# A change to a kernel

A Trainium2 kernel in raw Bass. Each change is traced through the code before it is run; then its result is given, and at the end why.

## The inputs

From the reference program:

~~~python
D_MODEL = 1024
BATCH = 1
SEQ = 512
DEPTH = 2
CHUNK = 64
N_MIXERS = 2
HEAD_SIZE = 64
N_HEADS = D_MODEL // HEAD_SIZE
D_FF = 4 * D_MODEL
CONV_WIDTH = 3
D_DECAY_LORA = 64
D_AAA_LORA = 64
D_MV_LORA = 32
D_GATE_LORA = 160
N_CONV_LAYERS = (DEPTH + 1) // 2
N_RWKV_LAYERS = DEPTH // 2
N_VRES = max(N_RWKV_LAYERS - 1, 0)
N_MOD = 6
NORM_EPS = 1e-6
GN_EPS = 64e-5
N_A_LAYERS = DEPTH // 2
N_B_LAYERS = DEPTH - N_A_LAYERS
GDN_HEADS = 8
GDN_DK = 128
GDN_DV = 128
GDN_KDIM = GDN_HEADS * GDN_DK
GDN_VDIM = GDN_HEADS * GDN_DV
QKV_DIM = 2 * GDN_KDIM + GDN_VDIM
GDN_PROJ_DIM = QKV_DIM + GDN_VDIM + 2 * GDN_HEADS
CONV_WIDTH_2 = 4
SB_HEADS = 8
SB_DH = D_MODEL // SB_HEADS
SB_DIM = SB_HEADS * SB_DH
Q_BLOCK = 128
D_FF_2 = -(-8 * D_MODEL // (3 * 256)) * 256
EPS = 1e-6
_drawn_inputs = setup_inputs
def setup_inputs(seed=0):
    out = dict(first_inputs(seed))
    for name, value in second_inputs(seed + 1).items():
        if name != "x":
            out[name + "_2"] = value
    return out
def setup_inputs(seed=0):
    import zlib
    import numpy as np
    out = dict(_drawn_inputs(seed))
    spreads = {}
    factors = {'rw_w1': 8.0,
     'rw_w2': 8.0,
     'rw_a0': 7.363,
     'rw_a1': 7.137,
     'rw_a2': 7.176,
     'rw_k_k': 2.97,
     'rw_ln_w': 7.011,
     'rw_ln_b': 8.0,
     'attn_norm_2': 5.245,
     'ffn_norm_2': 5.213,
     'gdn_o_gain_2': 8.0,
     'kv_norm_2': 24.507,
     'k_gain_2': 24.186,
     'sb_q_gain_2': 23.656}
    for name, (base, spread) in spreads.items():
        noise = np.random.default_rng([zlib.crc32(name.encode()), seed]).standard_normal(out[name].shape)
        drawn = base * np.exp(spread * noise) if base else spread * noise
        out[name] = __import__('jax').numpy.asarray(drawn.astype(out[name].dtype))
    for name, factor in factors.items():
        out[name] = (out[name] * factor).astype(out[name].dtype)
    return out
~~~

## The kernel

This version passes the check below. Parts that the changes do not touch are left out, as marked.

~~~python
from contextlib import ExitStack
import numpy as np
import concourse.bass as bass
from concourse import mybir
from concourse.alu_op_type import AluOpType as ALU
F32 = mybir.dt.float32
F32R = mybir.dt.float32r
ACT = mybir.ActivationFunctionType
SCRATCH = 4096
P = 128
T = 512
KT = 8
# ... lines 13 to 15 left out
    at = 0
# ... lines 17 to 51 left out
STREAM = {
    "cin": (12, 8, 256), "cout": (4, 8, 256), "m1": (32, 8, 256), "m2": (32, 16, 128),
    "lwa": (1, 8, 256), "lg": (1, 8, 160), "rkv": (12, 8, 256), "wo": (4, 8, 256),
    "gab": (1, 8, 128), "gin": (16, 8, 256), "gout": (4, 8, 256), "kv": (8, 8, 256), "sq": (4, 8, 256),
    "so": (4, 8, 256), "gu": (44, 8, 256), "dn": (32, 11, 128), "ada": (48, 4, 512),
}
def order():
    out = []
    def add(name, a, b):
        out.extend((name, i) for i in range(a, b))
# ... lines 62 to 68 left out
            add("dn", 16 * layer + 8 * g, 16 * layer + 8 * g + 8)
    add("cin", 0, 12)
    add("cout", 0, 4)
    mlp(0)
    for i in range(40):
        out.insert(2 * i + 1, ("ada", 8 + i))
    add("lwa", 0, 1)
    add("lg", 0, 1)
    add("rkv", 0, 12)
    add("wo", 0, 4)
    mlp(1)
    add("gab", 0, 1)
# ... lines 81 to 88 stand in the diff
class Tally:
    def __init__(self, handle):
        self.handle, self.n, self.value, self.final = handle, 0, {}, False
    def up(self, *step):
        self.n += 1
        if not self.final and step in self.value:
            raise ValueError(f"{self.handle.name} {step} counted twice")
        if self.final and self.value.get(step) != self.n:
            raise ValueError(f"{self.handle.name} {step} counted otherwise")
        self.value[step] = self.n
        return self.handle, 1
    def at(self, *step):
        return self.handle, (self.value[step] if self.final else 1)
# ... lines 102 to 124 left out
    def then_inc(self, sem, n):
        return self
# ... lines 127 to 133 left out
    def wait_ge(self, sem, value):
        pass
# ... lines 136 to 138 left out
    def wait_ge(self, sem, value):
        if self.reached.get(sem.name, 0) < value:
            self.reached[sem.name] = value
            self.e.wait_ge(sem, value)
# ... lines 143 to 160 left out
def build(nc, x, cols, tab, w, lo2, out):
    ctx = ExitStack()
    with ctx:
        at = [SCRATCH + 128]
# ... lines 165 to 172 left out
        HH = place("HH", [P, KT, T], F32R)
        HL = place("HL", [P, KT, T], F32R)
# ... lines 175 to 223 left out
        hi, half, out_act = tally("weight_high"), tally("input_high"), tally("out_activated")
# ... lines 225 to 228 left out
        scan_vec, gdn_vec, att_vec = tally("scan_vector"), tally("gdn_vector"), tally("att_vector")
        took, scaled = tally("input_read"), tally("weight_scaled")
# ... lines 231 to 233 left out
        number = {sched[pos]: j for j, pos in enumerate(chunk)}
        def shape(j):
            return STREAM[sched[chunk[j]][0]]
        def runs(name, a, n):
            return [number[name, i] for i in range(a, a + n)]
        J = {"conv_in": runs("cin", 0, 12), "conv_out": runs("cout", 0, 4), "r": runs("rkv", 0, 4),
             "k": runs("rkv", 4, 4), "v": runs("rkv", 8, 4), "wo": runs("wo", 0, 4), "ab": runs("gab", 0, 1),
             "gout": runs("gout", 0, 4), "kk": runs("kv", 0, 4), "vv": runs("kv", 4, 4), "qq": runs("sq", 0, 4),
             "so": runs("so", 0, 4), "lora": runs("lwa", 0, 1) + runs("lg", 0, 1)}
# ... lines 243 to 251 left out
        for tag, js in J.items():
            for n, j in enumerate(js):
# ... lines 254 to 256 left out
                elif tag == "vv":
                    spent[j] = ("vv", 4 * n + 3)
# ... lines 259 to 262 left out
            flush[key] = list(pending)
            for b in pending:
                sml.use(("mod", b), mod, b)
            pending.clear()
        def plan_upto(key, j):
            take[key] = []
            while j < len(chunk) and done[0] <= chunk[j]:
                name, i = sched[done[0]]
                take[key].append(done[0])
                done[0] += 1
                if name == "ada" and i % 2:
                    pending.append(i // 2)
# ... lines 275 to 281 stand in the diff
        turn = [sum(1 for p in range(pos) if p % 3 == pos % 3) for pos in range(len(sched))]
        def landed(pos):
            return s_st[pos % 3], 16 * (turn[pos] + 1)
        def sync_load(e, pos):
            name, i = sched[pos]
            _, kt, c = STREAM[name]
            if pos >= 3:
                before, b = sched[pos - 3]
                if before == "ada":
                    e.wait_ge(*ada.at(b, 3))
                else:
                    e.wait_ge(*lo.at(number[before, b]))
# ... lines 294 to 312 left out
        def scalar_take(e, key):
            for pos in take[key]:
                if sched[pos][0] != "ada":
                    scalar_high(e, number[sched[pos]])
        def vector_take(e, key):
            vector_columns(e, key)
            for pos in take[key]:
# ... lines 320 to 322 left out
                else:
                    if name == "lwa":
                        vector_scale(e, pos)
                    vector_low(e, number[sched[pos]])
# ... lines 327 to 422 left out
            e.tensor_tensor(v, g, g, ALU.mult).then_inc(*norm_vec.up("both", "g2"))
            e.wait_ge(*norm_vec.at("both", "g2"))
            e.tensor_scalar(v, v, 1e-6, None, ALU.add).then_inc(*norm_vec.up("both", "v"))
            yield
            e.wait_ge(*norm_act.at("both", "exp"))
            e.tensor_tensor(t, r, r, ALU.mult).then_inc(*norm_vec.up("both", "r2"))
            e.wait_ge(*norm_vec.at("both", "r2"))
            e.tensor_tensor(t, t, v, ALU.mult).then_inc(*norm_vec.up("both", "r"))
            e.wait_ge(*norm_vec.at("both", "r"))
            e.tensor_scalar(t, t, -0.5, 1.5, ALU.mult, ALU.add).then_inc(*norm_vec.up("both", "s"))
            e.wait_ge(*norm_vec.at("both", "s"))
            e.tensor_tensor(t, t, r, ALU.mult).then_inc(*norm_vec.up("both", "rstd"))
            e.wait_ge(*norm_vec.at("both", "rstd"))
            e.tensor_tensor(v, v, t, ALU.mult).then_inc(*norm_vec.up("both", "root"))
            e.tensor_tensor(r, g, CC[:, b:b + 8], ALU.mult).then_inc(*norm_vec.up("both", "gain"))
# ... lines 438 to 466 left out
        def scalar_rms(e, tag, eps=1e-6):
            e.table("natural_log_exp_and_others")
            e.wait_ge(*norm_mm.at(tag))
            scalar_rsqrt(e, RST[:, :], sml.tile(("rms", tag))[:, :], 1.0 / D, eps, norm_act, tag)
        def vector_rms(e, tag, eps=1e-6):
            e.wait_ge(*norm_act.at(tag, "exp"))
            if tag == "sb":
# ... lines 474 to 481 left out
        def vector_split(e, tag, gcol, bcol, of=None, ks=range(KT)):
            def low(k):
                e.wait_ge(*half.at(tag, k))
                t = tmp.tile(("split", tag, k))
                if bcol:
                    e.scalar_tensor_tensor(out=HL[:, k, :], in0=t, scalar=bcol(k), in1=HH[:, k, :].bitcast(F32),
                                           op0=ALU.add, op1=ALU.subtract).then_inc(*norm_vec.up(tag, "lo", k))
                else:
                    e.tensor_tensor(HL[:, k, :], t, HH[:, k, :].bitcast(F32),
# ... lines 491 to 501 left out
        def read(tag, last, k):
            return took.at(tag, k) if k < KT - 1 else mm.at(*last)
        def scalar_split(e, tag, bcol, free, of=None):
            if free and not of:
                e.wait_ge(*mm.at(*free))
            for k in range(KT):
                e.wait_ge(*norm_vec.at(tag, "t", k))
                if of:
                    e.wait_ge(*read(of, free, k))
                e.activation(HH[:, k, :], tmp.tile(("split", tag, k)), ACT.Identity,
                             bias=bcol(k) if bcol else 0.0).then_inc(*half.up(tag, k))
        def split_high(tag):
            return lambda k: half.at(tag, k)
        def split_low(tag):
            return lambda k: norm_vec.at(tag, "lo", k)
        def tensor_group(e, tag, n, group, k, H, L, high, low):
# ... lines 518 to 521 left out
            if k == 0:
                for m in group:
                    e.wait_ge(*big.free((tag, m)))
            if n == 0:
                e.wait_ge(*high(k))
            for m in group:
                ps, cs = big.tile((tag, m)), slice(P * (m - first), P * (m - first) + P)
                e.matmul(ps[:, :], wh[:, k, cs], H[:, k, :], start=(k == 0), stop=False)
                e.matmul(ps[:, :], wl[:, k, cs], H[:, k, :], start=False, stop=False)
            if n == 0:
                e.wait_ge(*low(k))
            for m in group:
                ps, cs = big.tile((tag, m)), slice(P * (m - first), P * (m - first) + P)
# ... lines 535 to 541 stand in the diff
                tensor_columns(e, ("take", j))
                _, kt, c = shape(j)
                e.wait_ge(*lo.at(j))
                tiles = [n * (c // P) + i for i in range(c // P)]
                for group in ([tiles] if n == 0 else [[m] for m in tiles]):
                    for k in range(0 if n else begun, kt):
                        if norm and n == 0 and k == kt - 1:
                            tensor_rms(e, norm)
                        tensor_group(e, tag, n, group, k, H, L, high, low)
                    if after and hooked:
                        for m in group:
                            after(m)
        def plan_residual(tag, squares):
# ... lines 555 to 561 left out
        def vector_residual(e, tag, gcol, layer, which, then=None):
            for m, ks in residual_turns(tag, then):
                if m % (8 // len(J[tag])) == 0:
                    vector_take(e, ("take", J[tag][m * len(J[tag]) // 8]))
                for k in ks[0]:
                    vector_low_input(e, then, k)
# ... lines 568 to 575 left out
                for k in ks[1]:
                    vector_low_input(e, then, k)
        def vector_low_input(e, tag, k):
            e.wait_ge(*half.at(tag, k))
            e.scalar_tensor_tensor(out=HL[:, k, :], in0=X[:, k, :], scalar=UNSCALED[tag](k),
                                   in1=HH[:, k, :].bitcast(F32), op0=ALU.mult,
                                   op1=ALU.subtract).then_inc(*norm_vec.up(tag, "lo", k))
        UNSCALED = {"ffn0": lambda k: col("ffn_norm", k), "ffn1": lambda k: col("ffn_norm", 8 + k),
                    "kv": lambda k: col("kv_norm", k), "attn1": lambda k: col("attn_norm", 8 + k)}
        def residual_turns(tag, then):
            for m in range(8):
                if not then:
                    yield m, ((), ())
                elif tag in ("gout", "so"):
# ... lines 590 to 592 left out
        def scalar_residual(e, tag, squares, then=None, before=None):
            for m, ks in residual_turns(tag, then):
                if m % (8 // len(J[tag])) == 0:
                    scalar_take(e, ("take", J[tag][m * len(J[tag]) // 8]))
                for k in ks[0]:
                    scalar_high_input(e, then, k, read(tag, (tag, 7), k))
# ... lines 599 to 604 left out
        def scalar_high_input(e, tag, k, free):
            e.wait_ge(*free)
            e.activation(HH[:, k, :], X[:, k, :], ACT.Identity, scale=UNSCALED[tag](k)).then_inc(*half.up(tag, k))
# ... lines 608 to 612 left out
        def plan_conv():
# ... lines 614 to 619 left out
            for n, j in enumerate(J["conv_in"]):
                plan_take(j)
                for m in (2 * n, 2 * n + 1):
                    if m % 6 in (0, 2):
                        big.use(("conv_in", m), out_act, "conv_in", m)
                        tmp.use(("gate", m), out_vec, "u", m + 1)
                    elif m % 6 in (1, 3):
# ... lines 627 to 631 left out
        def conv_high(k):
            return out_act.at("conv_hi", k)
        def conv_low(k):
            return out_vec.at("conv_lo", k)
        def tensor_conv(e):
# ... lines 637 to 639 left out
            tensor_dense(e, "conv_in", HH, HL, split_high("conv"), split_low("conv"))
            tensor_columns(e, ("need", "conv_out"))
            tensor_dense(e, "conv_out", GH, GL, conv_high, conv_low)
        def scalar_conv(e):
# ... lines 644 to 651 left out
            for n, j in enumerate(J["conv_in"]):
                scalar_take(e, ("take", j))
                for m in (2 * n, 2 * n + 1):
                    k = 2 * (m // 6) + m % 2
                    if m % 6 in (0, 2):
                        e.wait_ge(*mm.at("conv_in", m))
                        e.wait_ge(*tmp.free(("gate", m)))
                        e.activation(tmp.tile(("gate", m)), big.tile(("conv_in", m))[:, :],
                                     ACT.Copy).then_inc(*out_act.up("conv_in", m))
                    elif m % 6 in (4, 5):
                        e.wait_ge(*out_vec.at("y", m))
                        e.wait_ge(*mod_mm.at(1))
                        e.activation(GH[:, k, :], CV[:, m % 2, :], ACT.Identity).then_inc(*out_act.up("conv_hi", k))
            scalar_residual(e, "conv_out", "mlp0")
        def vector_conv(e):
# ... lines 667 to 694 left out
            for n, j in enumerate(J["conv_in"]):
                vector_take(e, ("take", j))
                for m in (2 * n, 2 * n + 1):
# ... lines 698 to 701 left out
                    if m % 6 in (1, 3):
                        e.wait_ge(*out_act.at("conv_in", m - 1))
# ... lines 704 to 718 left out
                    elif m % 6 in (4, 5):
# ... lines 720 to 722 left out
                        e.wait_ge(*out_act.at("conv_hi", k))
# ... lines 724 to 737 left out
        def plan_up(tag):
            for n, j in enumerate(J[tag]):
                plan_take(j)
                for m in (2 * n, 2 * n + 1):
                    big.use((tag, m), out_act, tag, "relu", m)
                    tmp.use((tag, m), out_vec, tag, m)
        def up_high(tag):
            return lambda k: out_act.at(tag, "high", k)
        def up_low(tag):
            return lambda k: out_vec.at(tag, k)
        def scalar_up(e, tag, before):
            for n, j in enumerate(J[tag]):
                scalar_take(e, ("take", j))
                for m in (2 * n, 2 * n + 1):
# ... lines 752 to 754 left out
                    e.activation(t, big.tile((tag, m))[:, :], ACT.Relu).then_inc(*out_act.up(tag, "relu", m))
                    e.wait_ge(*out_act.at(tag, "relu", m))
                    e.activation(t, t, ACT.Square).then_inc(*out_act.up(tag, "square", m))
                    e.wait_ge(*out_act.at(tag, "square", m))
                    e.wait_ge(*mm.at(*before))
                    e.activation(GH[:, m, :], t, ACT.Identity).then_inc(*out_act.up(tag, "high", m))
        def vector_up(e, tag):
            for n, j in enumerate(J[tag]):
                vector_take(e, ("take", j))
                for m in (2 * n, 2 * n + 1):
                    e.wait_ge(*out_act.at(tag, "high", m))
# ... lines 766 to 774 left out
        def tensor_mlp(e, a):
            tensor_columns(e, ("need", f"mlp{a}"))
            tensor_rms(e, f"mlp{a}")
            for g in range(2):
                tensor_dense(e, f"up{a}{g}", HH, HL, split_high(f"mlp{a}"), split_low(f"mlp{a}"))
# ... lines 780 to 806 left out
        def gate_high(tag):
            return lambda k: out_act.at(tag, "high", k)
        def gate_low(tag):
            return lambda k: out_vec.at(tag, "low", k)
        def scalar_gate(e, tag, before, norm):
            for n, j in enumerate(J[tag]):
                scalar_take(e, ("take", j))
                if n == 0 and norm:
                    scalar_rms(e, norm)
                t = tmp.tile((tag, n))
                e.wait_ge(*out_vec.at(tag, "scaled", n))
                e.activation(t, t, ACT.Silu).then_inc(*out_act.up(tag, "silu", n))
                e.wait_ge(*out_vec.at(tag, "value", n))
                e.wait_ge(*mm.at(*before))
                e.activation(GH[:, n, :], t, ACT.Identity).then_inc(*out_act.up(tag, "high", n))
        def vector_gate(e, tag, norm):
            for n, j in enumerate(J[tag]):
                vector_take(e, ("take", j))
                if n == 0 and norm:
                    vector_rms(e, norm)
                    e.wait_ge(*norm_vec.at(norm, "rstd"))
# ... lines 828 to 832 left out
                e.wait_ge(*out_act.at(tag, "silu", n))
# ... lines 834 to 838 left out
                e.wait_ge(*out_act.at(tag, "high", n))
# ... lines 840 to 846 left out
        def tensor_swiglu(e, a):
            for g in range(2):
                tensor_dense(e, f"gu{a}{g}", HH, HL, split_high(f"ffn{a}"), split_low(f"ffn{a}"),
                             norm=None if g else f"ffn{a}")
                tensor_dense(e, f"dn{a}{g}", GH, GL, gate_high(f"gu{a}{g}"), gate_low(f"gu{a}{g}"))
        def scalar_swiglu(e, a, before, squares, then):
            for g in range(2):
                scalar_gate(e, f"gu{a}{g}", (f"dn{a}0", 7) if g else before, None if g else f"ffn{a}")
                scalar_residual(e, f"dn{a}{g}", squares if g else None, then if g else None, (f"gu{a}1", 21))
        def vector_swiglu(e, a, then):
            for g in range(2):
                vector_gate(e, f"gu{a}{g}", None if g else f"ffn{a}")
                vector_residual(e, f"dn{a}{g}", None, 0, 0, then if g else None)
# ... lines 860 to 875 left out
        def plan_projections():
# ... lines 877 to 881 left out
            big.use(("lora", 0), out_act, "lora", 1)
            plan_mix("G")
            plan_take(J["lora"][1])
            big.use(("lora", 2), out_act, "lora", 2)
            big.use(("lora", 3), out_act, "lora", 3)
            for tag in "rkv":
                plan_mix(tag)
                for n, j in enumerate(J[tag]):
                    plan_take(j)
                    for m in (2 * n, 2 * n + 1):
                        big.use((tag, m), out_act, tag, m)
# ... lines 893 to 898 left out
        def tensor_lora(e):
# ... lines 900 to 904 left out
            for tag, c0 in (("h", 0), ("d", P)):
                for k in range(KT):
                    e.wait_ge(*norm_vec.at(tag, "lo", k))
                    for part, (a, b) in enumerate(((wh, HH), (wl, HH), (wh, HL))):
# ... lines 909 to 913 left out
                    else:
                        o.then_inc(*took.up(tag, k))
# ... lines 916 to 921 left out
            for k in range(KT):
                e.wait_ge(*half.at("mixG", k))
                for i, c0 in ((2, 0), (3, 32)):
                    ps = big.tile(("lora", i))
                    e.matmul(ps[:, :], wh[:, k, c0:c0 + P], HH[:, k, :], start=(k == 0), stop=False)
                    e.matmul(ps[:, :], wl[:, k, c0:c0 + P], HH[:, k, :], start=False, stop=False)
                e.wait_ge(*norm_vec.at("mixG", "lo", k))
                for i, c0 in ((2, 0), (3, 32)):
                    o = e.matmul(big.tile(("lora", i))[:, :], wh[:, k, c0:c0 + P], HL[:, k, :], start=False,
# ... lines 931 to 933 left out
                if k < KT - 1:
                    o.then_inc(*took.up("G", k))
        def tensor_projections(e):
# ... lines 937 to 941 left out
            for tag in "rkv":
                tensor_dense(e, tag, HH, HL, split_high("mix" + tag), split_low("mix" + tag),
                             lambda m: next(pre) if 1 < m < 2 + AHEAD else None, tag == "v")
            return {("pre", 0): pre}
        def scalar_lora(e, i):
# ... lines 947 to 949 left out
            e.activation(into[r0:r1, :], big.tile((run, bank))[r0:r1, :], fn).then_inc(*out_act.up("lora", i))
        def scalar_projections(e):
# ... lines 952 to 954 left out
            for k in range(KT):
# ... lines 956 to 958 left out
                e.activation(HH[:, k, :], tmp.tile(("ht", k)), ACT.Identity,
                             bias=modcol(1, 0, k)).then_inc(*half.up("h", k))
            for k in range(KT):
                e.wait_ge(*scan_pool.at("diff", k))
                e.wait_ge(*took.at("h", k))
                e.activation(HH[:, k, :], VV[:, k, :], ACT.Identity).then_inc(*half.up("d", k))
# ... lines 965 to 972 left out
            for tag, then in (("r", "k"), ("k", "v"), ("v", None)):
                for n, j in enumerate(J[tag]):
                    scalar_take(e, ("take", j))
                    for m in (2 * n, 2 * n + 1):
# ... lines 977 to 979 left out
                        e.activation(KEPT[tag][:, m, :], big.tile((tag, m))[:, :],
                                     ACT.Copy).then_inc(*out_act.up(tag, m))
# ... lines 982 to 984 left out
        def vector_mix(e, tag, n):
            def low(k):
                e.wait_ge(*half.at("mix" + tag, k))
                e.tensor_tensor(HL[:, k, :], tmp.tile(("split", "mix" + tag, k)), HH[:, k, :].bitcast(F32),
# ... lines 989 to 998 left out
        def vector_projections(e):
# ... lines 1000 to 1003 left out
            def low(k):
                e.wait_ge(*half.at("h", k))
                e.tensor_tensor(HL[:, k, :], HT[:, k, 1:T + 1], HH[:, k, :].bitcast(F32),
# ... lines 1007 to 1014 left out
            for k in range(KT):
                e.wait_ge(*half.at("d", k))
                e.tensor_tensor(HL[:, k, :], VV[:, k, :], HH[:, k, :].bitcast(F32),
# ... lines 1018 to 1042 left out
        st0, j0 = wo0 % 3, number["wo", 0] % 3
# ... lines 1044 to 1179 left out
        def tensor_pre(e, m):
# ... lines 1181 to 1183 left out
            e.wait_ge(*out_act.at("lora", 3))
# ... lines 1185 to 1229 left out
                o = e.matmul(prep_b.tile(("at", m))[rows(hh), 64 * c:64 * c + 64], RI[b][rows(hh), c, 128:192],
                             tb("idk", rows(hh)), start=True, stop=True)
# ... lines 1232 to 1296 left out
            e.activation(RH[b][:, :, 64:128], h64(prep_b.tile(("at", m))[:, :]),
                         ACT.Copy).then_inc(*scan_act.up("at", m))
# ... lines 1299 to 1313 left out
        def vector_pre(e, m):
# ... lines 1315 to 1319 left out
            e.wait_ge(*out_act.at("k", m))
            e.tensor_scalar(T6, KK[:, m, :], col("k_k", m), None, ALU.mult).then_inc(*scan_vec.up("kk", m))
# ... lines 1322 to 1376 left out
            e.tensor_tensor(TT[b][:, :, :], BG[b][:, :, 128:192], over(tb2("up"), 8),
                            ALU.mult).then_inc(*scan_vec.up("t00", m))
# ... lines 1379 to 1387 left out
        def pool_pre(e, m):
# ... lines 1389 to 1395 left out
            e.wait_ge(*scan_vec.at("kk", m))
            e.tensor_tensor(BP[:, :], T6, T5, ALU.mult).then_inc(*scan_pool.up("b0", m))
            e.wait_ge(*scan_act.at("em", m))
            e.wait_ge(*out_act.at("r", m))
# ... lines 1400 to 1546 left out
        def scalar_post(e, m):
# ... lines 1548 to 1565 left out
            e.activation(HH[:, m, :], KK[:, m, :], ACT.Identity).then_inc(*scan_act.up("high", m))
            yield
        def vector_post(e, m):
# ... lines 1569 to 1614 left out
            e.tensor_tensor(HL[:, m, :], y, HH[:, m, :].bitcast(F32), ALU.subtract).then_inc(*scan_vec.up("low", m))
            yield
        def tensor_wo(e, n):
# ... lines 1618 to 1620 left out
            for k in range(3):
                tensor_group(e, "wo", 0, [0, 1], k, HH, HL, scan_high, scan_low)
            yield
            for k in range(3, 7):
                tensor_group(e, "wo", 0, [0, 1], k, HH, HL, scan_high, scan_low)
# ... lines 1626 to 1644 left out
        def tensor_rwkv(e):
            begun = tensor_projections(e)
            e.wait_ge(*out_act.at("v", 7))
# ... lines 1648 to 1650 left out
            tensor_dense(e, "wo", HH, HL, scan_high, scan_low, begun=7)
# ... lines 1652 to 1657 left out
        def vector_rwkv(e):
            begun = vector_projections(e)
            e.wait_ge(*mm.at("v", 7))
            e.wait_ge(*out_act.at("v", 7))
# ... lines 1662 to 1666 left out
        def pool_rwkv(e):
# ... lines 1668 to 1678 left out
            e.wait_ge(*out_act.at("v", 7))
# ... lines 1680 to 1695 left out
        SETS = []
# ... lines 1697 to 1722 left out
        def gdn_order():
            ahead_ = [("project", h) for h in range(8) for _ in range(GDN_PROJECT)]
            out, ahead_ = ahead_[:24], ahead_[24:]
            for h in range(9):
                for i in range(GDN_FRONT):
# ... lines 1728 to 1737 left out
                    if h == 8:
                        if i % 2 == 0 and i < 14:
                            out.append(("split", i // 2))
                        if i % 2 and i > 6:
                            out.append(("gout", 0))
# ... lines 1743 to 1751 left out
        def plan_weights(h, n):
# ... lines 1753 to 1756 left out
            due.extend((number[sched[pos]], part) for pos in take["take", j] for part in range(2))
# ... lines 1758 to 1818 left out
        def plan_gdn():
# ... lines 1820 to 1829 left out
            in_turn(GDN, {"project": plan_project, "head": plan_head, "low": plan_low, "split": no_steps,
                          "take": plan_weights_late, "gout": plan_gout})
            plan_settle("gdn", len(due))
            plan_residual("gout", "ffn0")
        def tensor_project(e, h):
            for n, j in enumerate(J[f"gin{h}"]):
# ... lines 1836 to 1838 left out
                for r in (2 * n, 2 * n + 1):
# ... lines 1840 to 1842 left out
                    for k in range(KT):
                        e.wait_ge(*norm_vec.at("attn0", "lo", k))
                        for part, (a, b) in enumerate(((wh, HH), (wl, HH), (wh, HL))):
# ... lines 1846 to 1890 left out
        def tensor_sums(e, h, r):
            sq = SETS[h % 2][("e", "w")[r]]
            e.wait_ge(*gdn_b.free(("sums", h)))
            e.wait_ge(*gdn_act.at("square", h, r))
            for c2 in range(4):
                o = e.matmul(gdn_b.tile(("sums", h))[:, 4 * r + c2:4 * r + c2 + 1], sq[:, P * c2:P * c2 + P],
# ... lines 1897 to 2029 left out
        def scalar_head(e, h):
# ... lines 2031 to 2051 left out
            e.activation(tiny(h, 3), tiny(h, 1), ACT.Ln).then_inc(*gdn_act.up("norm", h, "ln"))
            e.wait_ge(*gdn_act.at("norm", h, "ln"))
            e.activation(tiny(h, 3), tiny(h, 3), ACT.Exp, scale=-0.5).then_inc(*gdn_act.up("norm", h, "exp"))
# ... lines 2055 to 2094 left out
        def vector_head(e, h):
# ... lines 2096 to 2138 left out
            e.wait_ge(*gdn_act.at("norm", h, "exp"))
            newton(e, nk, nk2, sk, "norm", h)
            e.wait_ge(*gdn_vec.at("norm", h, "rstd"))
# ... lines 2142 to 2149 left out
            e.tensor_tensor(TTh[:, :, :], AL[:, :, 64:128], bc(tg2("up")), ALU.mult).then_inc(*gdn_vec.up("t00", h))
# ... lines 2151 to 2235 left out
        def tensor_gout(e):
            e.wait_ge(*lo.at(J["gout"][0]))
            e.wait_ge(*gdn_act.at("raw", 7, 3))
            for k in range(7):
                tensor_group(e, "gout", 0, [0, 1], k, HH, HL, out_high, out_low)
                yield
        def tensor_gdn(e):
            project = tensor_project(e, 0)
            tensor_rms(e, "attn0", EX)
            tensor_dense(e, "ab", HH, HL, split_high("attn0"), split_low("attn0"))
# ... lines 2246 to 2262 left out
            in_turn(GDN[24:], {"project": lambda h: tensor_project(e, h), "head": lambda h: tensor_head(e, h),
                               "low": no_steps, "split": no_steps, "gout": lambda _: tensor_gout(e),
                               "take": lambda key: tensor_weights(e, key)},
                    {("project", 0): project})
            tensor_dense(e, "gout", HH, HL, out_high, out_low, begun=7)
        def scalar_out(e, k):
            e.wait_ge(*mm.at("gin7", 3))
            e.wait_ge(*gdn_vec.at("of", k))
            e.activation(HH[:, k, :], OF[:, k, :], ACT.Identity).then_inc(*half.up("o", k))
            yield
        def scalar_gdn(e):
# ... lines 2274 to 2295 left out
            in_turn(GDN[24:], {"project": lambda h: scalar_project(e, h), "head": lambda h: scalar_head(e, h),
                               "low": no_steps, "split": lambda k: scalar_out(e, k), "gout": no_steps,
                               "take": lambda key: scalar_weights(e, key)},
                    {("project", 0): project})
            scalar_residual(e, "gout", "ffn0", "ffn0")
        def vector_out(e, k):
            e.wait_ge(*half.at("o", k))
            e.tensor_tensor(HL[:, k, :], OF[:, k, :], HH[:, k, :].bitcast(F32),
                            ALU.subtract).then_inc(*norm_vec.up("o", "lo", k))
            yield
        def vector_gdn(e):
# ... lines 2307 to 2341 left out
            in_turn(GDN[24:], {"project": lambda h: vector_project(e, h), "head": lambda h: vector_head(e, h),
                               "low": lambda key: vector_late(e, key), "split": lambda k: vector_out(e, k),
                               "take": lambda key: vector_weights(e, key), "gout": no_steps},
                    {("project", 0): project})
            vector_settle(e, "gdn")
            vector_residual(e, "gout", None, 0, 0, "ffn0")
        def pool_gdn(e):
# ... lines 2349 to 2353 left out
            in_turn(GDN, {"project": no_steps, "head": lambda h: pool_head(e, h), "low": no_steps,
                          "split": no_steps, "gout": no_steps, "take": no_steps})
# ... lines 2356 to 2359 left out
        SQ = place("SQ", [P, 2, T], F32, ar_at + 49152)
        LFT = [place(f"LF{b}", [P, 1280], F32, (w_at, ar_at + 49152)[b % 2] + 5120 * (b // 2)) for b in range(4)]
        ZST = [place(f"ZS{b}", [P, T], F32, (w_at, ar_at + 49152)[b % 2] + 10240 + 2048 * (b // 2)) for b in range(4)]
        ATT = [place(f"AT{b}", [P, T], F32, (w_at, ar_at + 49152)[b % 2] + 14336 + 2048 * (b // 2)) for b in range(4)]
        NORMED = {"kk": (KS, "k_gain"), "qq": (QS, "q_gain")}
        SCALE = P ** -0.5
        OFF = (0, 512, 896, 1152)
        score_b, rest_b, out_b = Ring(PS[0:2]), Ring(PS[2:4]), Ring(PS[4:8])
        ATTEND = [(h + i, j) for h in (0, 4) for j in (3, 2, 1, 0) for i in range(4)]
        def unit(t):
            return [ATTEND[t]] if 0 <= t < len(ATTEND) else []
        RCOL = MOD[:, 0:4]
# ... lines 2372 to 2384 stand in the diff
                    out_b.use(("o", h), att_vec, "low", h)
                score_b.use(("z", h, j), att_act, "abs", h, j)
# ... lines 2387 to 2392 stand in the diff
                for i in range(4 * n, 4 * n + 4):
                    big.use(("vv", i), out_act, "vv", i)
                    if i == 0:
# ... lines 2396 to 2403 stand in the diff
        def tensor_norm(e, tag, m):
            e.wait_ge(*att_act.at(tag, "square", m))
            e.wait_ge(*sml.free((tag, m)))
            e.matmul(sml.tile((tag, m))[:, :], tb("ones"), SQ[:, m % 2, :], start=True,
                     stop=True).then_inc(*att_mm.up(tag, m))
        def scalar_norm(e, tag, m):
            e.table("natural_log_exp_and_others")
            into, s = SQ[:, m % 2, :], tmp.tile((tag, m))
            e.wait_ge(*att_vec.at(tag, m, "sum"))
            e.activation(into, s, ACT.Ln).then_inc(*att_act.up(tag, m, "ln"))
            e.wait_ge(*att_act.at(tag, m, "ln"))
            e.activation(into, into, ACT.Exp, scale=-0.5).then_inc(*att_act.up(tag, m, "exp"))
        def vector_norm_sum(e, tag, m):
            e.wait_ge(*att_mm.at(tag, m))
            e.wait_ge(*tmp.free((tag, m)))
            e.scalar_tensor_tensor(out=tmp.tile((tag, m)), in0=sml.tile((tag, m))[:, :], scalar=1.0 / P, in1=EX[:, :],
                                   op0=ALU.mult, op1=ALU.add).then_inc(*att_vec.up(tag, m, "sum"))
        def vector_norm(e, tag, m):
            into, rstd, s = NORMED[tag][0], SQ[:, m % 2, :], tmp.tile((tag, m))
            e.wait_ge(*att_act.at(tag, m, "exp"))
            e.tensor_tensor(s, s, rstd, ALU.mult).then_inc(*att_vec.up(tag, m, "r"))
            e.wait_ge(*att_vec.at(tag, m, "r"))
            e.scalar_tensor_tensor(out=s, in0=s, scalar=-0.5, in1=rstd, op0=ALU.mult,
                                   op1=ALU.mult).then_inc(*att_vec.up(tag, m, "s"))
            e.wait_ge(*att_vec.at(tag, m, "s"))
            e.scalar_tensor_tensor(out=rstd, in0=s, scalar=1.5, in1=rstd, op0=ALU.add,
                                   op1=ALU.mult).then_inc(*att_vec.up(tag, m, "rstd"))
            e.wait_ge(*att_vec.at(tag, m, "rstd"))
            e.tensor_tensor(into[:, m, :], into[:, m, :], rstd, ALU.mult).then_inc(*att_vec.up(tag, "normed", m))
        def scalar_normed(e, tag):
# ... lines 2434 to 2461 stand in the diff
        def tensor_attend(e):
# ... lines 2463 to 2469 stand in the diff
                for h, j in unit(t - 4):
                    e.wait_ge(*att_vec.at("weight", h, j))
                    if j == 3:
                        e.wait_ge(*out_act.at("vv", 15))
                        e.wait_ge(*out_b.free(("o", h)))
                    e.matmul(out_b.tile(("o", h))[:, P * j:T], VT[:, j, P * h:P * h + P], ATT[h % 4][:, 0:T - P * j],
                             start=(j == 3), stop=(j == 0), skip_group_check=True).then_inc(*att_mm.up("o", h, j))
                for h, j in unit(t - 1):
                    w_ = T - P * j
                    pr = rest_b.tile(("rest", h, j))
                    e.wait_ge(*rest_b.free(("rest", h, j)))
                    e.wait_ge(*att_vec.at("fail", h, j))
                    for j2 in range(j, 4):
                        w2 = T - P * j2
                        o = e.matmul(pr[:, w_ - w2:w_], tb("tri" if j2 == j else "ones"),
                                     LFT[h % 4][:, OFF[j2]:OFF[j2] + w2], start=(j2 == j), stop=(j2 == 3))
                    o.then_inc(*att_mm.up("rest", h, j))
# ... lines 2487 to 2493 stand in the diff
                    e.activation(Aw, Aw, ACT.Exp).then_inc(*att_act.up("exp", h, j))
                for h, j in unit(t):
                    w_ = T - P * j
                    L, Z = LFT[h % 4][:, OFF[j]:OFF[j] + w_], ZST[h % 4][:, 0:w_]
                    ps = score_b.tile(("z", h, j))
                    e.wait_ge(*att_mm.at("z", h, j))
                    if j < 3:
                        e.wait_ge(*att_vec.at("log", h, j + 1))
                    elif h > 3:
                        e.wait_ge(*att_vec.at("log", h - 4, 0))
                    e.activation(Z, ps[:, 0:w_], ACT.Identity, scale=SCALE).then_inc(*att_act.up("z", h, j))
                    if h > 3:
# ... lines 2506 to 2511 left out
                for h, j in unit(t - 5):
                    if j == 0:
                        e.wait_ge(*att_mm.at("o", h, 0))
                        e.activation(HH[:, h, :], out_b.tile(("o", h))[:, :], ACT.Copy).then_inc(*att_act.up("high", h))
        def vector_attend(e):
            for t in range(len(ATTEND) + 6):
                for h, j in unit(t - 1):
# ... lines 2519 to 2521 left out
                    e.scalar_tensor_tensor(out=L, in0=Z, scalar=0.0, in1=L, op0=ALU.max,
                                           op1=ALU.add).then_inc(*att_vec.up("softplus", h, j))
                    e.wait_ge(*att_vec.at("softplus", h, j))
                    e.tensor_tensor(L[:, 0:P], L[:, 0:P], tb("sup"), ALU.mult).then_inc(*att_vec.up("fail", h, j))
                    e.tensor_tensor(Z[:, 0:P], Z[:, 0:P], tb("sup"), ALU.mult).then_inc(*att_vec.up("masked", h, j))
                for h, j in unit(t - 2):
                    w_ = T - P * j
                    e.wait_ge(*att_mm.at("rest", h, j))
                    e.wait_ge(*att_vec.at("masked", h, j))
                    if j < 3:
                        e.wait_ge(*att_mm.at("o", h, j + 1))
                    elif h > 3:
                        e.wait_ge(*att_mm.at("o", h - 4, 0))
                    e.scalar_tensor_tensor(out=ATT[h % 4][:, 0:w_], in0=rest_b.tile(("rest", h, j))[:, 0:w_],
                                           scalar=-1.0, in1=ZST[h % 4][:, 0:w_], op0=ALU.mult,
                                           op1=ALU.add).then_inc(*att_vec.up("log", h, j))
                for h, j in unit(t - 3):
                    Aw = ATT[h % 4][:, 0:P]
                    e.wait_ge(*att_act.at("exp", h, j))
                    e.tensor_tensor(Aw, Aw, tb("sup"), ALU.mult).then_inc(*att_vec.up("weight", h, j))
                for h, j in unit(t - 6):
                    if j == 0:
                        e.wait_ge(*att_act.at("high", h))
                        e.tensor_tensor(HL[:, h, :], out_b.tile(("o", h))[:, :], HH[:, h, :].bitcast(F32),
                                        ALU.subtract).then_inc(*att_vec.up("low", h))
        def attended_high(k):
            return att_act.at("high", k)
# ... lines 2549 to 2556 stand in the diff
                for i in range(4 * n, 4 * n + 4):
                    ps, ts = big.tile(("vv", i)), slice(P * (i % 4), P * (i % 4) + P)
                    e.wait_ge(*big.free(("vv", i)))
                    if i == 0:
                        e.wait_ge(*norm_vec.at("sb", "rstd"))
                        e.wait_ge(*sml.free(("rcol",)))
                        for q in range(4):
                            o = e.matmul(sml.tile(("rcol",))[:, q:q + 1], RST[:, P * q:P * q + P], tb("ident")[:, 0:1],
                                         start=True, stop=True)
                        o.then_inc(*att_mm.up("rcol"))
                    if i == 1:
                        tensor_norm(e, "kk", 7)
                    for k in range(KT):
# ... lines 2570 to 2605 stand in the diff
                if n == 0:
                    e.wait_ge(*att_mm.at("rcol"))
# ... lines 2608 to 2618 stand in the diff
        def pool_sb(e):
            pool_squares(e, "ffn1")
        plan_conv()
        plan_mlp(0, "rwkv")
        plan_rwkv(plan_projections())
        plan_mlp(1, "final")
        plan_gdn()
        plan_swiglu(0, "sb")
        plan_sb()
        plan_swiglu(1, None)
        def tensor_program(e):
            tensor_conv(e)
            tensor_mlp(e, 0)
            tensor_rwkv(e)
            tensor_mlp(e, 1)
            tensor_gdn(e)
            tensor_swiglu(e, 0)
            tensor_sb(e)
            tensor_swiglu(e, 1)
        def scalar_program(e):
            e.dma_start(X[:, :, :], x).then_inc(s_x, 16)
            e.dma_start(TB[:, :], tab[:, 0:NMAIN]).then_inc(s_tab, 16)
            for k in (2, 3, 5):
                load_first(e, k)
            scalar_conv(e)
            scalar_mlp(e, 0, ("conv_out", 7), "rwkv")
# ... lines 2645 to 2651 stand in the diff
            vector_conv(e)
            vector_mlp(e, 0)
# ... lines 2654 to 2660 stand in the diff
            pool_conv(e)
            pool_squares(e, "rwkv")
            pool_rwkv(e)
            pool_squares(e, "final")
            pool_gdn(e)
            pool_squares(e, "sb")
            pool_sb(e)
        def sync_program(e):
            e.dma_start(CC[:, :], cols).then_inc(s_cols, 16)
            for k in (0, 1):
                load_first(e, k)
            for pos in range(len(sched)):
# ... lines 2673 to 2685 left out
                if sched[pos] == ("so", 2):
                    e.wait_ge(*att_vec.at("low", 7))
# ... lines 2688 to 2714 left out
def layout(inputs):
# ... lines 2716 to 2758 left out
    w = {
# ... lines 2760 to 2764 left out
        "gab": chunks(gab, 128), "gin": chunks(np.concatenate(heads, axis=1)), "gout": chunks(g["gdn_w_out_2"][0]),
        "kv": chunks(g["w_kv_2"]), "sq": chunks(g["sb_w_q_2"][0]), "so": chunks(g["sb_w_out_2"][0]),
# ... lines 2767 to 2785 left out
~~~

## The check

Each version is built for the chip and then run in the instruction-level simulator with its race detector on. The run must end, and the outputs must be finite and agree with the reference within bounds. A version can fail by a data race, a semaphore race, a deadlock, NaN or inf, wrong values, a read of memory that it has not written, or a refusal by the build. The simulator fills memory that was never written with NaN and refuses most reads of bytes that still belong to an earlier tile. The race detector takes semaphore waits and drains, with what follows from them, as order. Queue order serves between TensorE's matmuls and transposes, except in the row-tile case below; on another engine it does not order a compute instruction's write after an earlier compute instruction's read, whatever the distance. It also counts as data races, when nothing orders them, two engines on one PSUM bank and 32-partition quadrant, reads included; two matmuls from different row tiles of one tiling mode into one bank and quadrant; and two Pool instructions in which different Q7 cores both read or both write the same 16 partitions, the cores being counted from each operand's start partition. A wait on an engine's compute instruction covers its earlier compute instructions. Most reads of SBUF or PSUM bytes last written under another tensor's name are refused, padding included.

## Change 1, to the kernel above

~~~diff
--- before.py
+++ after.py
@@ -81,8 +81,8 @@
     add("gin", 0, 16)
     add("gout", 0, 4)
     ffn(0)
+    add("sq", 0, 4)
     add("kv", 0, 8)
-    add("sq", 0, 4)
     add("so", 0, 4)
     ffn(1)
     return out
@@ -275,7 +275,7 @@
         def plan_take(j):
             plan_columns(("take", j))
             stop = number["rkv", 11] if j <= number["rkv", 11] else len(chunk)
-            if number["sq", 0] <= j <= number["sq", 3]:
+            if number["kv", 4] <= j <= number["kv", 7]:
                 stop = number["so", 1]
             plan_upto(("take", j), min(j + 2, stop))
         big, sml, tmp = Ring(PS[0:4]), Ring(PS[4:8]), Ring([TMP[:, 0, :], TMP[:, 1, :]])
@@ -535,7 +535,7 @@
                 o = e.matmul(ps[:, :], wh[:, k, cs], L[:, k, :], start=False, stop=(k == kt - 1))
                 if k == kt - 1:
                     o.then_inc(*mm.up(tag, m))
-                elif tag in ("r", "k", "gout", "so") and m == 7:
+                elif tag in ("r", "k", "gout", "so", "qq") and m == 7:
                     o.then_inc(*took.up(tag, k))
         def tensor_dense(e, tag, H, L, high, low, after=None, hooked=True, begun=0, norm=None):
             for n, j in enumerate(J[tag]):
@@ -2372,13 +2372,15 @@
         def plan_norm(tag, m):
             sml.use((tag, m), att_vec, tag, m, "sum")
             tmp.use((tag, m), att_vec, tag, m, "rstd")
+        def normed_ahead(tag, m):
+            return [(tag, m - 1)] if m else [("qq", 7)] if tag == "kk" else []
         def plan_normed(tag):
             for n, j in enumerate(J[tag]):
                 plan_take(j)
                 for m in (2 * n, 2 * n + 1):
                     big.use((tag, m), att_vec, tag, "gain", m)
-                    if m:
-                        plan_norm(tag, m - 1)
+                    for t, i in normed_ahead(tag, m):
+                        plan_norm(t, i)
         def plan_attend():
             for h, j in ATTEND:
                 if j == 3:
@@ -2387,6 +2389,7 @@
                 rest_b.use(("rest", h, j), att_vec, "log", h, j)
         def plan_sb():
             plan_rms("sb")
+            plan_normed("qq")
             plan_normed("kk")
             for n, j in enumerate(J["vv"]):
                 plan_take(j)
@@ -2396,8 +2399,6 @@
                         sml.use(("rcol",), att_vec, "rcol")
                     if i == 1:
                         plan_norm("kk", 7)
-            plan_normed("qq")
-            plan_norm("qq", 7)
             plan_upto("attend", number["so", 1])
             plan_attend()
             plan_residual("so", "ffn1")
@@ -2434,28 +2435,34 @@
             for n, j in enumerate(J[tag]):
                 scalar_take(e, ("take", j))
                 for m in (2 * n, 2 * n + 1):
-                    if m == 1 and tag == "kk":
-                        scalar_rms(e, "sb")
-                    if m:
-                        scalar_norm(e, tag, m - 1)
+                    if m == 7 and tag == "qq":
+                        for k in range(KT):
+                            scalar_high_input(e, "kv", k, read("qq", ("qq", 7), k))
                     e.wait_ge(*mm.at(tag, m))
                     if m > 1:
                         e.wait_ge(*att_vec.at(tag, "normed", m - 2))
-                    elif tag == "qq":
-                        e.wait_ge(*att_vec.at("kk", "normed", 6 + m))
+                    elif tag == "kk":
+                        e.wait_ge(*att_vec.at("qq", "normed", 6 + m))
                     e.activation(SQ[:, m % 2, :], big.tile((tag, m))[:, :],
                                  ACT.Square).then_inc(*att_act.up(tag, "square", m))
+                    if m == 1 and tag == "qq":
+                        scalar_rms(e, "sb")
+                    for t, i in normed_ahead(tag, m):
+                        scalar_norm(e, t, i)
         def vector_normed(e, tag):
             into, gain = NORMED[tag]
             for n, j in enumerate(J[tag]):
                 vector_take(e, ("take", j))
                 for m in (2 * n, 2 * n + 1):
-                    if m == 1 and tag == "kk":
+                    if m == 1 and tag == "qq":
                         vector_rms(e, "sb")
                         e.wait_ge(*norm_vec.at("sb", "eps"))
-                    if m:
-                        vector_norm_sum(e, tag, m - 1)
-                        vector_norm(e, tag, m - 1)
+                    if m == 7 and tag == "qq":
+                        for k in range(KT):
+                            vector_low_input(e, "kv", k)
+                    for t, i in normed_ahead(tag, m):
+                        vector_norm_sum(e, t, i)
+                        vector_norm(e, t, i)
                     e.wait_ge(*att_act.at(tag, "square", m))
                     e.tensor_scalar(into[:, m, :], big.tile((tag, m))[:, :], col(gain), None,
                                     ALU.mult).then_inc(*att_vec.up(tag, "gain", m))
@@ -2463,7 +2470,7 @@
             for t in range(-1, len(ATTEND) + 4):
                 for h, j in unit(t + 1):
                     if j == 3:
-                        e.wait_ge(*att_vec.at("qq", "normed", h))
+                        e.wait_ge(*att_vec.at("kk", "normed", h))
                     e.wait_ge(*score_b.free(("z", h, j)))
                     e.matmul(score_b.tile(("z", h, j))[:, 0:T - P * j], KS[:, h, P * j:P * j + P], QS[:, h, P * j:T],
                              start=True, stop=True).then_inc(*att_mm.up("z", h, j))
@@ -2487,7 +2494,7 @@
         def scalar_attend(e):
             for t in range(len(ATTEND) + 5):
                 if t == 1:
-                    e.wait_ge(*att_vec.at("qq", "normed", 7))
+                    e.wait_ge(*att_vec.at("kk", "normed", 7))
                 for h, j in unit(t - 3):
                     Aw = ATT[h % 4][:, 0:T - P * j]
                     e.wait_ge(*att_vec.at("log", h, j))
@@ -2549,8 +2556,13 @@
         def attended_low(k):
             return att_vec.at("low", k)
         def tensor_sb(e):
-            tensor_dense(e, "kk", HH, HL, split_high("kv"), split_low("kv"),
-                         lambda m: tensor_norm(e, "kk", m - 1) if m else None, norm="sb")
+            def normed(tag):
+                def after(m):
+                    for t, i in normed_ahead(tag, m):
+                        tensor_norm(e, t, i)
+                return after
+            tensor_dense(e, "qq", HH, HL, split_high("attn1"), split_low("attn1"), normed("qq"), norm="sb")
+            tensor_dense(e, "kk", HH, HL, split_high("kv"), split_low("kv"), normed("kk"))
             for n, j in enumerate(J["vv"]):
                 wh, wl = halves(j)
                 e.wait_ge(*lo.at(j))
@@ -2570,36 +2582,28 @@
                         for part, (a, b) in enumerate(((wh, HH), (wh, HL), (wl, HH))):
                             o = e.matmul(ps[:, 0:256], b[:, k, ts], a[:, k, :], start=(k == 0 and part == 0),
                                          stop=(k == KT - 1 and part == 2))
-                        if i == 15 and k < KT - 1:
-                            o.then_inc(*took.up("vv", k))
                     o.then_inc(*mm.up("vv", i))
-            tensor_dense(e, "qq", HH, HL, split_high("attn1"), split_low("attn1"),
-                         lambda m: tensor_norm(e, "qq", m - 1) if m else None)
-            tensor_norm(e, "qq", 7)
             tensor_attend(e)
             tensor_dense(e, "so", HH, HL, attended_high, attended_low)
         def scalar_sb(e):
+            scalar_normed(e, "qq")
             scalar_normed(e, "kk")
             for n, j in enumerate(J["vv"]):
                 scalar_take(e, ("take", j))
                 for i in range(4 * n, 4 * n + 4):
                     if i == 1:
                         scalar_norm(e, "kk", 7)
-                    if i == 15:
-                        for k in range(KT):
-                            scalar_high_input(e, "attn1", k, read("vv", ("vv", 15), k))
                     e.wait_ge(*mm.at("vv", i))
                     e.wait_ge(*att_vec.at("rcol"))
                     e.activation(VT[:, i % 4, 256 * n:256 * n + 256], big.tile(("vv", i))[:, 0:256], ACT.Identity,
                                  scale=RCOL[:, i % 4:i % 4 + 1]).then_inc(*out_act.up("vv", i))
-            scalar_normed(e, "qq")
-            scalar_norm(e, "qq", 7)
             scalar_take(e, "attend")
             e.table("natural_log_exp_and_others")
             e.wait_ge(*lo.at(number["so", 1]))
             scalar_attend(e)
             scalar_residual(e, "so", "ffn1", "ffn1")
         def vector_sb(e):
+            vector_normed(e, "qq")
             vector_normed(e, "kk")
             for n, j in enumerate(J["vv"]):
                 vector_take(e, ("take", j))
@@ -2608,11 +2612,6 @@
                     e.tensor_copy(RCOL, sml.tile(("rcol",))[:, 0:4]).then_inc(*att_vec.up("rcol"))
                     vector_norm_sum(e, "kk", 7)
                     vector_norm(e, "kk", 7)
-            for k in range(KT):
-                vector_low_input(e, "attn1", k)
-            vector_normed(e, "qq")
-            vector_norm_sum(e, "qq", 7)
-            vector_norm(e, "qq", 7)
             vector_take(e, "attend")
             vector_attend(e)
             vector_residual(e, "so", None, 0, 0, "ffn1")
@@ -2645,7 +2644,7 @@
             scalar_rwkv(e)
             scalar_mlp(e, 1, ("wo", 7), "final")
             scalar_gdn(e)
-            scalar_swiglu(e, 0, ("gout", 7), "sb", "kv")
+            scalar_swiglu(e, 0, ("gout", 7), "sb", "attn1")
             scalar_sb(e)
             scalar_swiglu(e, 1, ("so", 7), None, None)
         def vector_program(e):
@@ -2654,7 +2653,7 @@
             vector_rwkv(e)
             vector_mlp(e, 1)
             vector_gdn(e)
-            vector_swiglu(e, 0, "kv")
+            vector_swiglu(e, 0, "attn1")
             vector_sb(e)
             vector_swiglu(e, 1, None)
         def pool_program(e):
~~~

### Trace

1. Hunks in order.
 - `order()`: the `sq` chunks stream before the `kv` chunks; both have shape (8, 256).
 - `plan_take`: the `stop` clause moves from `sq` to `kv` 4..7.
 - `tensor_group`: `qq` tile 7 now increments `took`.
 - `normed_ahead` is new; `plan_normed` uses it for the `sml`, `tmp` and `big` rings.
 - `plan_sb`: `qq`, `kk`, `vv`, then attend.
 - `scalar_normed` and `vector_normed`: the `sb` rms moves to `qq` m=1, the `kv` input split to `qq` m=7, and scalar norms go after the square.
 - `tensor_attend` and `scalar_attend`: waits change from `qq` to `kk` normed.
 - `tensor_sb`, `scalar_sb`, `vector_sb`: reordered; the `took` on `vv` and the tail norm of `qq` 7 are gone.
 - The two swiglu calls now prepare `attn1` instead of `kv`.

2. Streaming. `sq` has 4 chunks and `kv` 8, so `so` keeps its position and number. For the last `vv` chunk, j + 2 equals `number["so", 1]`, so `min(j + 2, stop)` gives the same value with or without the clause. The staging index `pos % 3` is unchanged for `so`. Nothing shifts for the later chunks.

3. Is HH overwritten for `kv` while `qq` reads it? `scalar_high_input(e, "kv", k, read("qq", ("qq", 7), k))` waits for `took.at("qq", k)` for k = 0..6 and `mm.at("qq", 7)` for k = 7. The increment sits on the last matmul for tile 7 at that k, which reads HL; tile 6 ran earlier. PE matmuls complete in program order, as the Trainium skill's TensorE page states. The vector's earlier read of HH for `attn1` precedes its `lo` increment, which the tensor waited for. HL is rewritten only after `half.at("kv", k)`. Both buffers are ordered.

4. Can the m=7 block hang? The scalar waits for `mm("qq", 7)`; tile 7 needs `big.free(("qq", 7))`, the gain of `qq` 3, long issued. `tensor_norm("qq", 5)` in `after(6)` needs square 5, also issued. After square 7 the scalar runs norm 6 and waits for the sum, which the vector issues after its `kv` lows and before waiting for square 7. No cycle there.

5. First trips. At m=1 the scalar squares tile 1, then runs `scalar_rms(e, "sb")`, then norm 0. The vector's `vector_rms` waits for that exp, then for eps, then for `att_mm` of `qq` 0, issued in `after(1)`. The tensor's rms matmul is before k=7 of the first group, so it does not depend on `mm("qq", 1)`. For `kk` m=0, `normed_ahead` gives `("qq", 7)` on all three engines and in the plan, and `kk` m=0's square waits for `qq` normed 6, the last reader of SQ[0]. For m=1 the wait is `qq` normed 7, which the vector issues during `kk` m=0. These close.

6. Values. `qq` now uses the `attn1` gain and `kk`/`vv` the `kv` gain, matching `split_high("attn1")` and `split_high("kv")`. EX is set at `qq` m=1 before its first use. RST is read for `rcol` after `norm_vec.at("sb", "rstd")`. No mismatch of inputs appears.

7. SQ against LFT[1]. Both start at `ar_at + 49152`. The first attend write there is h=1 at t=1, after `e.wait_ge(*att_vec.at("kk", "normed", 7))`; `kk` 7 is now the last norm. That wait covers all earlier vector reads. Unit 0 goes to `w_at`, after the scalar's `e.wait_ge(*lo.at(number["so", 1]))` and `att_mm` z(0, 3).

8. PSUM at the start of attend. `big` is PS[0:4]; `score_b` is a separate `Ring(PS[0:2])`. The last four users of the four `big` banks are now `vv` 12, 13, 14 and 15, one per bank whatever the starting slot. Their only reader is the scalar: `e.activation(VT[...], big.tile(("vv", i))[:, 0:256], ...)`, incrementing `out_act` at `vv` i. Before the change, tiles `qq` 4..7 came last.

9. Is z(0, 3) held behind these reads? At t = -1 the tensor runs `unit(0)` = (0, 3): it waits for `att_vec.at("kk", "normed", 0)` and `score_b.free(("z", 0, 3))`, then a matmul writes PS[0] with `start=True`. The `kk` 0 wait was met before `vv` started. The latest scalar-output wait on the tensor queue is `big.free(("vv", 15))`, which is `out_act` at `vv` 11. The explicit `e.wait_ge(*out_act.at("vv", 15))` stands in `unit(t - 4)`, reached at t = 4. So none of the `out_act` increments for `vv` 12..15 is waited for before the write.

10. Could `score_b.free` close it? The body of `Ring` is left out. The only uses planned on this ring are `score_b.use(("z", h, j), att_act, "abs", h, j)`, so its first tile has no earlier user of its own. The `big.use(("vv", i), ...)` record is on another object. The explicit waits at other bank handovers, such as `out_act.at("v", 7)` in `tensor_rwkv`, fit rings that do not know each other's tiles.

11. What ordered this handover before? The removed block ended in `tensor_norm(e, "qq", 7)`, which waits for square `qq` 7; the scalar reached that after waiting for normed `qq` 5, and this lies after the gains of `qq` 4 and 5. The `qq` tiles themselves had waited through `big.free` for `vv` 12..15. Those waits are gone from this place. The moved `tensor_norm(e, "kk", 7)` is at `vv` i=1, too early to help.

12. The same gap for z(1, 3) in PS[1]: at t = 0 its waits are `kk` normed 1 and the ring's free, again nothing on `vv` 12..15. In `unit(t - 1)`, `rest` (0, 3) at t = 1 waits for `fail`, which follows the scalar's attend work and so all of its `vv` reads. PS[2:4] are safe.

13. Is elapsed time a defence? Twenty-four or more matmuls may separate `mm` `vv` 12 from z(0, 3), but no semaphore links the scalar's read to the PE write. The PSUM page of the Trainium skill asks for a semaphore guard by bank × quadrant. All four quadrants are shared here, and the widths, 256 and 128 columns, both start at column 0.

14. Weighing: the input split, the norms and the streaming order hold. The unordered pair, scalar read of a late `vv` tile in PS[0] or PS[1] against the first score matmuls, exists on every schedule and is met before attend yields values. The forecast is a data race on a PSUM bank; the residual doubt is the unseen `Ring`.

Verdict before the run: it fails with a data race (chance of passing: 8 in 100).

### Result

The version failed with a data race.

~~~text
PsumBankConflict: PSUM bank conflict (core 0): PE WRITE(ps0) and the earlier Activation READ(ps0) both use PSUM bank 0, partitions 0-31, and nothing orders them: the earlier instruction is Activation instruction #1008 and engine PE is only synchronized with Activation instructions through #1006.
Prior Instruction I-2944 : ACT Activation wait:S[dense_summed]>=293 out=[dt.float32@VT_127_set+768:[[4096, 128], [1, 256]]] in=[dt.float32@ps0_set:[[512, 128], [1, 256]], 0, dt.float32@MOD_59_set:[[96, 128], [1, 1]], 0] func=ActivationFunctionType.Identity  update:S[out_activated]++1
Current Instruction I-23519 :  PE Matmult out=[dt.float32@ps0_set:[[512, 128], [1, 128]]] in=[dt.float32@QS_128_set+384:[[4096, 128], [1, 128]], dt.float32@KS_126_set+384:[[4096, 128], [1, 128]]] start_tensor_calc=True stop_tensor_calc=True tile_size=(128, 128) tile_position=(0, 0)  update:S[att_summed]++1
~~~

## Trying a fix

Steps 8 to 11 found this fault. The Activation READ(ps0), #1008 with output VT+768, is the copy of vv 12; the Matmult into ps0 is z(0, 3). PE knows Activation only through #1006. One wait for out_act vv 15 before attend also covers ps1, ps2 and ps3.

~~~diff
--- before.py
+++ after.py
@@ -2584,4 +2584,5 @@
                                          stop=(k == KT - 1 and part == 2))
                     o.then_inc(*mm.up("vv", i))
+            e.wait_ge(*out_act.at("vv", 15))
             tensor_attend(e)
             tensor_dense(e, "so", HH, HL, attended_high, attended_low)
~~~

The wait puts all scalar reads of vv 12 to 15 before the first score matmul. It closes no cycle: those reads need only the vv matmuls and rcol, all already issued by the tensor engine, and scalar work before them does not need attend. The later wait for vv 15 becomes redundant. The remaining risk is a second ordering fault that the stop at z(0, 3) hid, perhaps in SQ, LFT or a left-out plan; the printed waits appear to cover those. Chance of passing: 88 in 100.

The patched version passed the check.

The run confirms that the added wait clears the race and that the check finds no second fault behind it; a chip was not tried. The patch cures it. It gives up some overlap: z(0, 3) now also waits for the copies of `vv` 13 to 15. One phrase of the try is inexact: `rcol` is not all issued by the tensor engine, because the copies wait for `att_vec.at("rcol")`, which the vector counts when it has copied the tensor engine's product.

## Why change 1 failed

The deciding rule is in the check and in the PSUM page of the Trainium skill: two engines on one bank and quadrant need a semaphore. Before the change, the `qq` tiles' `big.free` waits covered `vv` 12 to 15, and the `qq` squares and norms covered the early `qq` banks. That page says the hardware does not arbitrate, so a chip could collide and read wrong `vv` values; the matmuls between make this less likely, but nothing excludes it.

The trace in hindsight. The forecast was right, and by the real cause. Step 9 decided it: it named z(0, 3) at t = -1, `vv` 11 as the last covered read, and the explicit wait at t = 4.

Two details are false, and neither bears on the forecast. Step 11 calls `tensor_norm(e, "kk", 7)` moved, but it already stood at `vv` i=1 before the change. Step 1 says that `plan_normed` uses `normed_ahead` for the `big` ring too, but it feeds only `plan_norm`, that is `sml` and `tmp`, and the `big.use` line is unchanged. Step 10 rested on the left-out body of `Ring`; the result settles that `score_b.free` does not cover tiles of `big`. Step 7's claim about `w_at` rests on left-out placement lines.

Step 12's second pair, `vv` 13 with z(1, 3) in PS[1], was not reported. The patched version orders it too, since the new wait precedes the whole of `tensor_attend`. Its run also agrees with steps 2 to 6 on streaming, the input split, the norms and the values.

To carry over. When a phase is moved from between two users of the same PSUM banks, and those banks are handed over through separate ring objects, list the waits that phase supplied. Then check that the first write to each bank is ordered after that bank's last reader, by a wait of its own or through other waits, and not merely that a later consumer is.
